# A change to a kernel

A Trainium2 kernel in Tile for eight cores. Each change is traced through the code before it is run; then its result is given, and at the end why.

## The inputs

From the reference program:

~~~python
D_MODEL = 2048
BATCH = 1
SEQ = 256
DEPTH = 2
PLE_DIM = 256
D_FF = 4 * D_MODEL
EPS = 1e-6
SB_HEADS = 8
SB_HEAD_DIM = D_MODEL // (2 * SB_HEADS)
SB_BLOCK = 128
SB_W = SB_HEADS * SB_HEAD_DIM
GLA_HEADS = 8
GLA_DV = D_MODEL // (2 * GLA_HEADS)
GLA_DK = GLA_DV // 2
GLA_GATE_RANK = 16
GLA_TAU = 16.0
GLA_CHUNK = 64
GLA_K = GLA_HEADS * GLA_DK
GLA_V = GLA_HEADS * GLA_DV
AB_SPLITS = [SB_W, 2 * SB_W, 3 * SB_W, 3 * SB_W + GLA_K, 3 * SB_W + 2 * GLA_K,
             3 * SB_W + 2 * GLA_K + GLA_V, 3 * SB_W + 2 * GLA_K + GLA_V + GLA_GATE_RANK]
AB_IN = 3 * SB_W + 2 * GLA_K + 2 * GLA_V + GLA_GATE_RANK
AB_OUT = SB_W + GLA_V
SSD_INNER = 2 * D_MODEL
SSD_HEAD_DIM = 64
SSD_HEADS = SSD_INNER // SSD_HEAD_DIM
SSD_GROUPS = 8
SSD_STATE = 128
SSD_CONV = 4
SSD_CHUNK = 128
SSD_BC = SSD_GROUPS * SSD_STATE
SSD_CONV_DIM = SSD_INNER + 2 * SSD_BC
SSD_IN = SSD_INNER + SSD_CONV_DIM + SSD_HEADS
kernel_name = "hybrid_stickbreak_gla_ssd_block"
F32 = jnp.float32
~~~

The reference program's inputs, by name, type and shape, before any split over the cores:

~~~text
x: bfloat16 [1, 256, 2048]
p: bfloat16 [2, 1, 256, 256]
norm_mix: bfloat16 [2, 2048]
norm_mlp: bfloat16 [2, 2048]
ab_w_in: bfloat16 [1, 2048, 6160]
ab_w_gate_up: bfloat16 [1, 16, 512]
ab_b_gate: bfloat16 [1, 512]
ab_gla_norm: bfloat16 [1, 128]
ab_w_out: bfloat16 [1, 2048, 2048]
ssd_w_in: bfloat16 [1, 2048, 10304]
ssd_conv_w: bfloat16 [1, 4, 6144]
ssd_conv_b: bfloat16 [1, 6144]
ssd_dt_bias: bfloat16 [1, 64]
ssd_a_log: bfloat16 [1, 64]
ssd_d: bfloat16 [1, 64]
ssd_norm: bfloat16 [1, 4096]
ssd_w_out: bfloat16 [1, 4096, 2048]
mlp_w_up: bfloat16 [2, 2048, 8192]
mlp_w_down: bfloat16 [2, 8192, 2048]
ple_w_proj: bfloat16 [2, 256, 2048]
ple_w_gate: bfloat16 [2, 2048, 2048]
final_norm: bfloat16 [2048]
~~~

## The kernel

This version passes the check below. Parts that the changes do not touch are left out, as marked.

~~~python
from contextlib import ExitStack
import concourse.bass as bass
from concourse import mybir
BF = mybir.dt.bfloat16
F32 = mybir.dt.float32
I32 = mybir.dt.int32
AF = mybir.ActivationFunctionType
OP = mybir.AluOpType
AX = mybir.AxisListType
C8 = ("core_a", "core_b", "hbm")
GROUPS = [list(range(8))]
D = 2048
# ... lines 13 to 29 left out
def kernel(tc, ins, outs):
    nc = tc.nc
    V, S, P, T = nc.vector, nc.scalar, nc.gpsimd, nc.tensor
    out = outs[0]
    es = ExitStack()
    with es:
        cp = es.enter_context(tc.tile_pool(name="const", bufs=1))
# ... lines 37 to 40 left out
        pp = es.enter_context(tc.tile_pool(name="psum", bufs=8, space=bass.MemoryType.PSUM))
        def psum(shape, dt=F32):
            return pp.tile(shape, dt, name="ps", tag="ps")
        def bc(ap_, shape):
            return ap_.to_broadcast(shape)
        def rcv_tile(w=256):
            big_ = ap.tile([128, 8 * 258], BF, name="rcv", tag="rcv", bufs=4)
# ... lines 48 to 50 left out
        onesb = cp.tile([128, 128], BF, name="onesb")
        V.memset(onesb[:], 1.0)
        def warm(n):
            ps = psum([128, 4, 128])
            for i in range(n):
                T.matmul(ps[:], lhsT=onesb[:], rhs=bc(onesb[:].unsqueeze(1), [128, 4, 128]), start=True, stop=True)
# ... lines 57 to 75 left out
        def load_blk(shape, tag, src, kstep, cstep, bufs=None, name=None, depth=4, depth2=None):
# ... lines 77 to 82 left out
        def xload(t):
            x_t = ap.tile([128, 8 * 258], BF, name="rcv", tag="rcv", bufs=4)[:, 0:D]
# ... lines 85 to 88 left out
        g0r = cp.tile([32, 128], BF, name="g0r")
# ... lines 90 to 99 left out
        wgu = cp.tile([32, 64], BF, name="wgu")
# ... lines 101 to 107 left out
            sdma(xo_t[:], ins["x"][0, t * 128:(t + 1) * 128, bass.ds(pid * 256, 256)])
            xo.append(xo_t)
        for k in range(0, 16, 8):
            wdma(win[:, k:k + 8, SK:SK + 128], wsrc[:, k:k + 8, bass.ds(pid * 128 + 1024, 128)], 3)
        prm = cp.tile([64, 128], BF, name="prm")
        V.memset(prm[:], 0.0)
        sdma(prm[16:20, :], ins["norm_mlp"].rearrange("l (j p) -> (l j) p", p=128))
        sdma(prm[20:22, :], ins["norm_mix"][1, bass.ds(pid * 256, 256)].rearrange("(j p) -> j p", p=128))
        for k in range(0, 16, 8):
            wdma(win[:, k:k + 8, GO:GO + 128], wsrc[:, k:k + 8, bass.ds(pid * 128 + 5136, 128)], 3)
        sdma(prm[23:27, :], ins["ssd_norm"][0].rearrange("(j p) -> j p", p=128))
        cw = ins["ssd_conv_w"][0]
        for k in range(2):
            sdma(prm[27 + k * 6:31 + k * 6, :], cw[k, bass.ds(pid * 512, 512)].rearrange("(j p) -> j p", p=128))
        for k in range(0, 16, 8):
            wdma(win[:, k:k + 8, SV:SV + 128], wsrc[:, k:k + 8, bass.ds(pid * 128 + 2048, 128)], 3)
        for k in range(2, 4):
            sdma(prm[27 + k * 6:31 + k * 6, :], cw[k, bass.ds(pid * 512, 512)].rearrange("(j p) -> j p", p=128))
        for i in range(2):
            sdma(prm[31 + i:31 + i + 19:6, :], cw[:, bass.ds(pid * 128 + 4096 + 1024 * i, 128)])
        wout = wp.tile([128, 16, 256], BF, name="wout", tag="w8", bufs=4)
        wos = rowsrc(ins["ab_w_out"][0])
        for k in range(0, 8, 4):
            wdma(wout[:, k:k + 4, :], wos[:, k:k + 4, :])
        cbv = ins["ssd_conv_b"][0]
        sdma(prm[51:55, :], cbv[bass.ds(pid * 512, 512)].rearrange("(j p) -> j p", p=128))
        sdma(prm[55:56, :], cbv[bass.ds(pid * 128 + 4096, 128)].rearrange("(j p) -> j p", p=128))
        sdma(prm[56:57, :], cbv[bass.ds(pid * 128 + 5120, 128)].rearrange("(j p) -> j p", p=128))
        for k in range(8, 16, 4):
            wdma(wout[:, k:k + 4, :], wos[:, k:k + 4, :])
        ptw = ap.tile([128, D], BF, name="ptw", tag="payr", bufs=2)
        ptok = ptw[:, 0:1024].rearrange("p (l t c) -> p l t c", l=2, t=2)
        sdma(ptok[:], ins["p"][:, 0].rearrange("l (t q) c -> q l t c", q=128))
        wproj = ptw[:, 1024:2048].rearrange("p (l k c) -> p l k c", l=2, k=2)
        sdma(wproj[:], ins["ple_w_proj"].rearrange("l (k p) c -> p l k c", p=128))
        up = [None, None]
        dn = [None, None]
        wg = [None, None]
        up[0] = wp.tile([128, 16, 1024], BF, name="up", tag="up")
        def load_up0(cs, depth):
            for c in cs:
                for k in range(0, 16, 4):
                    wdma(up[0][:, k:k + 4, c:c + 256], rowsrc(ins["mlp_w_up"][0])[:, k:k + 4, c:c + 256], depth)
        load_up0((0, 256), 4)
        rows_b = cp.tile([128, 24], BF, name="rows_b")
        sdma(rows_b[:, 0:8], ins["ssd_dt_bias"][0].partition_broadcast(128))
        sdma(rows_b[:, 8:16], ins["ssd_a_log"][0].partition_broadcast(128))
        sdma(rows_b[:, 16:24], ins["ssd_d"][0].partition_broadcast(128))
        gfin = cp.tile([128, 256], BF, name="gfin")
        sdma(gfin[:], ins["final_norm"][:].partition_broadcast(128))
        def aff(tile_ap, pattern, cmp, fill, base, cm):
            P.affine_select(out=tile_ap, in_=tile_ap, pattern=pattern, compare_op=cmp, fill=fill, base=base,
                            channel_multiplier=cm)
        identf = cp.tile([128, 128], F32, name="identf")
        P.memset(identf[:], 0.0)
        aff(identf[:], [[-1, 128]], OP.not_equal, 1.0, 0, 1)
        identb = cp.tile([128, 128], BF, name="identb")
        V.tensor_copy(identb[:], identf[:])
        onesf = cp.tile([128, 128], F32, name="onesf")
        V.memset(onesf[:], 1.0)
        neghalf = cp.tile([128, 1], F32, name="neghalf")
        V.memset(neghalf[:], -0.5)
# ... lines 170 to 179 stand in the diff
        V.memset(sgn[0:64, :], 1.0)
        V.memset(sgn[64:128, :], -1.0)
        qsc = cp.tile([128, 1], F32, name="qsc")
        V.memset(qsc[0:64, :], 0.125)
        V.memset(qsc[64:128, :], 1.0)
        ga = a1.tile([32, 256], BF, name="ga", bufs=1)
        V.memset(ga[:], 1.0)
        ke = a1.tile([128, 3, 64], BF, name="ke", bufs=1)
        V.memset(ke[:], 0.0)
        warm(8)
        g0T = cp.tile([128, 32], F32, name="g0T")
        pps = psum([128, 32], BF)
        T.transpose(pps[:, 0:17], g0r[0:17, :], identb[0:17, 0:17])
        V.tensor_copy(g0T[:, 0:17], pps[:, 0:17])
        xT = a1.tile([128, 16, 256], BF, name="xT", bufs=1)
        h = [None, None]
        r0, sss = [], []
        for t in range(2):
            junk = junks[t]
            ss = ap.tile([128, 1], F32, name="ss")
            S.activation(junk[:], xs[t][:], AF.Square, accum_out=ss[:])
            sss.append(ss)
        for t in range(2):
            for q in range(4):
                ps = psum([128, 4, 128], BF)
                for k in range(4):
                    kk = q * 4 + k
                    T.transpose(ps[:, k, :], xs[t][:, kk * 128:(kk + 1) * 128], identb[:])
                if q != 3:
                    V.tensor_tensor(out=xT[:, q * 4:(q + 1) * 4, t * 128:(t + 1) * 128], in0=ps[:],
                                    in1=bc(g0T[:, q * 4:(q + 1) * 4].unsqueeze(2), [128, 4, 128]), op=OP.mult)
                else:
                    for k in range(4):
                        S.activation(xT[:, 12 + k, t * 128:(t + 1) * 128], ps[:, k, :], AF.Copy, scale=g0T[:, 12 + k:13 + k])
        for t in range(2):
            ss = sss[t]
            V.tensor_scalar(out=ss[:], in0=ss[:], scalar1=1.0 / D, scalar2=EPS, op0=OP.mult, op1=OP.add)
            r_ = ap.tile([128, 1], F32, name="r0")
            P.tensor_tensor(out=r_[:], in0=ss[:], in1=neghalf[:], op=OP.pow)
            r0.append(r_)
        big = cp.tile([128, 128], BF, name="big")
        V.tensor_scalar(out=big[:], in0=ge_rc[:], scalar1=1e30, scalar2=None, op0=OP.mult)
        nbig = cp.tile([128, 128], BF, name="nbig")
        V.tensor_scalar(out=nbig[:], in0=ge_rc[:], scalar1=-1e30, scalar2=None, op0=OP.mult)
        lebd = cp.tile([128, 128], F32, name="lebd")
        V.tensor_copy(lebd[:], le_rc[:])
        V.memset(lebd[0:64, 64:128], 0.0)
        gtbd = cp.tile([128, 128], F32, name="gtbd")
        V.tensor_copy(gtbd[:], gt_rc[:])
        V.memset(gtbd[64:128, 0:64], 0.0)
        cumT = cp.tile([128, 128], F32, name="cumT")
        V.tensor_scalar(out=cumT[:], in0=lebd[:], scalar1=-1.0 / 16, scalar2=None, op0=OP.mult)
        sfxT = cp.tile([128, 128], F32, name="sfxT")
        V.tensor_scalar(out=sfxT[:], in0=gtbd[:], scalar1=-1.0 / 16, scalar2=None, op0=OP.mult)
        le8 = cp.tile([128, 128], F32, name="le8")
        V.tensor_scalar(out=le8[:], in0=le_rc[:], scalar1=0.125, scalar2=None, op0=OP.mult)
        turn = {}
        def lane(key, n):
            turn[key] = turn.get(key, -1) + 1
            return f"{key}{turn[key] % n}"
        def gather(t, dst, src):
            with tc.collective(replica_groups=GROUPS, shared_outs=[dst[:]], sems=1, stream=lane(f"m{t}", 4)) as cc:
# ... lines 242 to 254 left out
        def tok_stat(src):
# ... lines 256 to 261 left out
            V.tensor_scalar(out=st[:], in0=ps[:], scalar1=1.0 / D, scalar2=EPS / 8, op0=OP.mult, op1=OP.add)
            return st
        def rsqrt_dg(s):
# ... lines 265 to 267 left out
            V.tensor_scalar(out=y[:].bitcast(I32), in0=s[:].bitcast(I32), scalar1=-0.5, scalar2=1597463007.0, op0=OP.mult, op1=OP.add)
            V.scalar_tensor_tensor(out=u[:], in0=y[:], scalar=s[:], in1=y[:], op0=OP.mult, op1=OP.mult)
            V.scalar_tensor_tensor(out=w[:], in0=u[:], scalar=-10.0 / 3, in1=u[:], op0=OP.add, op1=OP.mult)
            V.scalar_tensor_tensor(out=y[:], in0=w[:], scalar=5.0, in1=y[:], op0=OP.add, op1=OP.mult)
            V.scalar_tensor_tensor(out=u[:], in0=y[:], scalar=s[:], in1=y[:], op0=OP.mult, op1=OP.mult)
            V.scalar_tensor_tensor(out=y[:], in0=u[:], scalar=-64.0 / 3, in1=y[:], op0=OP.add, op1=OP.mult)
# ... lines 274 to 279 left out
        def stat_sum(statg):
            s = ap.tile([128, 1], F32, name="rs_s", bufs=2)
            V.tensor_reduce(out=s[:], in_=statg[:, :, 0], axis=AX.X, op=OP.add)
# ... lines 283 to 319 left out
        for t in range(2):
            T.transpose(psx[0:16, t, :], gl_s[:, t, :], identb[:])
# ... lines 322 to 332 left out
        V.tensor_scalar(out=mm[:], in0=psg[:], scalar1=-40.0, scalar2=None, op0=OP.max)
# ... lines 334 to 350 left out
        V.scalar_tensor_tensor(out=sqT[:], in0=psSQ[:], scalar=sc, in1=rb0[:], op0=OP.mult, op1=OP.mult)
        V.tensor_scalar(out=nsqT[:], in0=sqT[:], scalar1=-1.0, scalar2=None, op0=OP.mult)
# ... lines 353 to 357 left out
        V.scalar_tensor_tensor(out=egr[:], in0=egq[:], scalar=qsc[:], in1=rb0[:], op0=OP.mult, op1=OP.mult)
# ... lines 359 to 361 left out
        V.tensor_tensor(out=qd[:], in0=psq[0:64, :], in1=egr[0:64, :], op=OP.mult)
        ki = a1.tile([64, 256], BF, name="g_ki", bufs=1)
        V.tensor_tensor(out=ki[:], in0=psq[64:128, :], in1=egr[64:128, :], op=OP.mult)
        V.tensor_tensor(out=skT[:], in0=psSK[:], in1=rb0[:], op=OP.mult)
# ... lines 366 to 374 left out
        for i, (q, b) in enumerate(QK):
            T.matmul(zp[:, i, :], lhsT=skT[:, tks[b]], rhs=sqT[:, tks[q]], start=True, stop=(b != q))
            if b == q:
                T.matmul(zp[:, i, :], lhsT=identb[:], rhs=nbig[:], start=False, stop=True)
        sp = a1.tile([128, 3, 128], F32, name="s_sp", bufs=1)
        V.tensor_scalar(out=sp[:], in0=zp[:], scalar1=40.0, scalar2=None, op0=OP.min)
# ... lines 381 to 386 left out
        V.tensor_tensor(out=scT[:], in0=scp[:], in1=bc(lebd[:].unsqueeze(1), V2), op=OP.mult)
        st_b = a1.tile([64, 3, 128], BF, name="g_stb", bufs=1)
        state = None
        for c in range(3):
# ... lines 391 to 393 left out
            else:
                V.scalar_tensor_tensor(out=ns[:], in0=state[:], scalar=egq[0:64, c * 64 + 63:c * 64 + 64],
                                       in1=dst_[0:64, c, :], op0=OP.mult, op1=OP.add)
            S.copy(st_b[:, c, :], ns[:])
            state = ns
        V.tensor_tensor(out=sp[:], in0=zp[:], in1=sp[:], op=OP.max)
# ... lines 400 to 402 left out
        V.tensor_tensor(out=gg[:], in0=psGO[:], in1=rb0[:], op=OP.mult)
        m1 = a1.tile([128, 256], F32, name="go_m", bufs=1)
        V.tensor_scalar(out=m1[:], in0=gg[:], scalar1=-40.0, scalar2=None, op0=OP.max)
# ... lines 406 to 420 left out
        for i, (q, b) in enumerate(QK):
# ... lines 422 to 424 left out
            if b == q:
                T.matmul(cps[:, i, :], lhsT=identb[:], rhs=big[:], start=False, stop=False)
# ... lines 427 to 429 left out
        V.tensor_scalar(out=rr[:], in0=rrp[:], scalar1=1.0 / 128, scalar2=EPS, op0=OP.mult, op1=OP.add)
        S.activation(rr[:], rr[:], AF.Ln)
        S.activation(rr[:], rr[:], AF.Exp, scale=-0.5)
        V.scalar_tensor_tensor(out=m1[:], in0=gg[:], scalar=g0T[:, 16:17], in1=m1[:], op0=OP.mult, op1=OP.mult)
        V.tensor_tensor(out=ogn[:], in0=og[:], in1=rr[:], op=OP.mult)
# ... lines 435 to 462 left out
        prmT = cp.tile([128, 64], F32, name="prmT")
        pps = psum([128, 64], BF)
        T.transpose(pps[:], prm[:], identb[0:64, 0:64])
        V.tensor_copy(prmT[:], pps[:])
        for t in range(2):
            ps = psum([128, 2, 128], BF)
            for j in range(2):
                T.transpose(ps[:, j, :], xo[t][:, j * 128:(j + 1) * 128], identb[:])
# ... lines 471 to 476 left out
        for l in range(2):
            ps = psum([128, 2, 256], BF)
            for t in range(2):
                for k in range(2):
                    T.transpose(ps[:, k, tks[t]], ptok[:, l, t, k * 128:(k + 1) * 128], identb[:])
# ... lines 482 to 484 left out
        hpp = cp.tile([128, 2, 256], F32, name="hpp")
# ... lines 486 to 491 left out
        hppt = cp.tile([128, 2, 256], F32, name="hppt")
# ... lines 493 to 498 left out
        hppg = cp.tile([128, 2, 256], F32, name="hppg")
        for j in range(2):
            V.tensor_scalar(out=hppg[:, j, :], in0=hpp[:, j, :], scalar1=prmT[:, 20 + j:21 + j], scalar2=None, op0=OP.mult)
        def send(t, pay):
            rc = rcv_tile()
            gather(t, rc, pay)
            rcv[t] = rc
# ... lines 506 to 511 left out
        rcv = [None, None]
        stg = [None, None]
        for t in range(2):
# ... lines 515 to 520 left out
            for j in range(2):
                V.scalar_tensor_tensor(out=pay[:, j * 128:(j + 1) * 128], in0=ps[:, j, :], scalar=prmT[:, 16 + j:17 + j],
                                       in1=hgm[t][:, j, :], op0=OP.mult, op1=OP.add)
            send(t, pay)
            hn = ap.tile([128, 2, 128], F32, name="h", tag="h", bufs=4)
            V.tensor_tensor(out=hn[:], in0=ps[:], in1=h[t][:], op=OP.add)
# ... lines 527 to 531 left out
        a2 = es.enter_context(tc.tile_pool(name="ph2", bufs=1, reuse_waits="tile"))
# ... lines 533 to 564 left out
        def up_mm(l, t, b, ms):
            if ms[0] == 0:
                ups[t, b] = psum([128, 4, 128])
            for m in ms:
                mm_ = b * 4 + m
                for k in range(16):
                    T.matmul(ups[t, b][:, m, :], lhsT=up[l][:, k, mm_ * 128:(mm_ + 1) * 128],
                             rhs=rcv[t][:, k // 2, (k % 2) * 128:(k % 2 + 1) * 128], start=(k == 0), stop=(k == 15))
# ... lines 573 to 595 left out
            m = stat_sum(stg[t])
            r = ap.tile([128, 1], F32, name="rs_r", bufs=4)
            V.reciprocal(r[:], m[:])
            return spread_dg(r)
        def r2_mm(t, dg):
            r2[t] = spread_mm(dg)
        def down_all(t, b, ms=(0, 1)):
            if b == 0:
                dps[t] = [psum([128, 128]) for _ in range(2)]
            for m in ms:
                ps = dps[t][m]
                for r in range(8):
                    for q in range(4):
                        T.matmul(ps[:], lhsT=dn[1][:, r * 8 + b * 4 + q, m * 128:(m + 1) * 128],
                                 rhs=segs[t][b][:, r, q * 128:(q + 1) * 128], start=(b == 0 and r == 0 and q == 0),
                                 stop=(b == 1 and r == 7 and q == 3))
        def down_sum(t):
            pay = new_pay()
            ds = ap.tile([128, 2, 128], F32, name="tg", bufs=1)
            for m in range(2):
                V.tensor_tensor(out=ds[:, m, :], in0=dps[t][m][:], in1=r2[t][:], op=OP.mult)
            V.tensor_tensor(out=jf(pay), in0=ds[:], in1=h[t][:], op=OP.add)
            rc = rcv_tile()
            gather(t, rc, pay)
            rcv[t] = rc
            hq_ = ap.tile([128, 2, 128], F32, name="hq")
            V.tensor_tensor(out=hq_[:], in0=ds[:], in1=h[t][:], op=OP.add)
            hq[t] = hq_
        rch, dsh = [None, None], [None, None]
        def down_sum_half(m):
            t = 1
            if m == 0:
                dsh[0] = ap.tile([128, 2, 128], F32, name="tg", bufs=1)
                dsh[1] = new_pay()
                hq[t] = ap.tile([128, 2, 128], F32, name="hq")
                rcv[t] = rcv_tile()
            ds, pay = dsh
            V.tensor_tensor(out=ds[:, m, :], in0=dps[t][m][:], in1=r2[t][:], op=OP.mult)
            V.tensor_tensor(out=pay[:, m * 128:(m + 1) * 128], in0=ds[:, m, :], in1=h[t][:, m, :], op=OP.add)
            gather(t, rcv[t][:, m * 4:m * 4 + 4, :].rearrange("p r f -> p (r f)").rearrange("p (r f) -> p r f", r=8),
                   pay[:, m * 128:(m + 1) * 128])
            V.tensor_tensor(out=hq[t][:, m, :], in0=ds[:, m, :], in1=h[t][:, m, :], op=OP.add)
        def hq_tok(t):
            pst = psum([128, 2, 128])
            for j in range(2):
                T.transpose(pst[:, j, :], hq[t][:, j, :], identf[:])
            hqt = ap.tile([128, 256], F32, name="hqt", tag="h", bufs=4)
            V.tensor_tensor(out=hqt[:], in0=pst[:].rearrange("p j f -> p (j f)"), in1=hppt[:, t, :], op=OP.add)
            hq[t] = hqt
        def mlp_down(l, t, banks):
            if banks[0] == 0:
                payr[t] = ap.tile([128, 8, 256], BF, name="payr", tag="payr", bufs=2)
            pay = payr[t]
            for b in banks:
                ps = psum([128, 4, 128])
                for m in range(4):
                    mm_ = b * 4 + m
                    for k in range(8):
                        T.matmul(ps[:, m, :], lhsT=dn[l][:, k, mm_ * 128:(mm_ + 1) * 128], rhs=act[t][:, k, :],
                                 start=(k == 0), stop=(k == 7))
                V.tensor_tensor(out=pay[:, 2 * b:2 * b + 2, :].rearrange("p s (j f) -> p (s j) f", j=2), in0=ps[:],
                                in1=bc(r2[t][:].unsqueeze(1), [128, 4, 128]), op=OP.mult)
            if banks[-1] == 3:
# ... lines 659 to 664 stand in the diff
                T.matmul(ps[:], lhsT=identb[:], rhs=rcv[t][:, r, :], start=(r == 0), stop=(r == 7))
            pay = ap.tile([128, 258], BF, name="pay", tag="pay", bufs=4)[:, 0:256]
            hv = h[t][:].rearrange("p j f -> p (j f)")
            V.tensor_tensor(out=pay[:], in0=ps[:], in1=hv, op=OP.add)
# ... lines 669 to 674 stand in the diff
            hq[t] = hq_
            hgm[t] = ap.tile([128, 2, 128], F32, name="hgm")
            for j in range(2):
                V.tensor_scalar(out=hgm[t][:, j, :], in0=hq_[:, j, :], scalar1=prmT[:, 20 + j:21 + j], scalar2=None,
                                op0=OP.mult)
        gate_mark = [None]
        def ple_gate(t):
            ps = psum([128, 2, 128])
            for m in range(2):
                for k in range(16):
                    T.matmul(ps[:, m, :], lhsT=wg[0][:, k, m * 128:(m + 1) * 128],
                             rhs=rcv[t][:, k // 2, (k % 2) * 128:(k % 2 + 1) * 128], start=(k == 0), stop=(k == 15))
            th = ap.tile([128, 2, 128], F32, name="th", tag="thrg", bufs=1)
            gate_mark[0] = S.activation(th[:], ps[:], AF.Tanh, scale=0.5)
            pay = new_pay()
            tg = ap.tile([128, 2, 128], F32, name="tg", bufs=1)
            V.tensor_tensor(out=tg[:], in0=th[:], in1=hppg[:, :, tks[t]], op=OP.mult)
            V.tensor_tensor(out=jf(pay[:]), in0=tg[:], in1=hgm[t][:], op=OP.add)
            send(t, pay)
            V.tensor_tensor(out=th[:], in0=th[:], in1=hpp[:, :, tks[t]], op=OP.mult)
            hn = ap.tile([128, 2, 128], F32, name="h", tag="h", bufs=4)
            V.tensor_tensor(out=hn[:], in0=th[:], in1=hq[t][:], op=OP.add)
            h[t] = hn
        warm(3)
        up_mm(0, 0, 0, (0, 1))
        send_stat(1)
        up_mm(0, 0, 0, (2, 3))
        up_ev(0, 0, 0)
        dg0 = r2_dg(0)
        mlp_up(0, 1, 0)
        r2_mm(0, dg0)
        mlp_up(0, 0, 1)
        rowf = cp.tile([128, 24], F32, name="rowf")
        V.tensor_copy(rowf[:], rows_b[:])
        a_neg = cp.tile([128, 8], F32, name="a_neg")
        S.activation(a_neg[:], rowf[:, 8:16], AF.Exp)
        V.tensor_scalar(out=a_neg[:], in0=a_neg[:], scalar1=-1.0, scalar2=None, op0=OP.mult)
        dhalf = cp.tile([128, 8], F32, name="dhalf")
        V.tensor_scalar(out=dhalf[:], in0=rowf[:, 16:24], scalar1=0.5, scalar2=None, op0=OP.mult)
        diag = a2.tile([128, 30, 128], BF, name="diag")
        for i in range(30):
            V.tensor_scalar(out=diag[:, i, :], in0=identb[:], scalar1=prmT[:, 27 + i:28 + i], scalar2=None, op0=OP.mult)
        up_mm(0, 1, 1, (0,))
        mlp_down(0, 0, (0, 1, 2, 3))
        dg1 = r2_dg(1)
        up_mm(0, 1, 1, (1, 2, 3))
# ... lines 721 to 726 stand in the diff
        send_stat(0)
        xcs, dts, das, zss, rhs_ = [None] * 2, [None] * 2, [None] * 2, [None] * 2, [None] * 2
        rst, rbs, xs2s, y2s, yTs = [None] * 2, [None] * 2, [None] * 2, [None] * 2, [None] * 2
        rb_m = [None, None]
        pss_ = [None]
        def fm(t, c0, ps_ap):
            for k in range(16):
                T.matmul(ps_ap, lhsT=ssi[:, k, c0:c0 + 128],
                         rhs=rcv[t][:, k // 2, (k % 2) * 128:(k % 2 + 1) * 128], start=(k == 0), stop=(k == 15))
        def tm(t, rhs, ps_ap):
            for k in range(16):
                T.matmul(ps_ap, lhsT=rcv[t][:, k // 2, (k % 2) * 128:(k % 2 + 1) * 128],
                         rhs=rhs(k), start=(k == 0), stop=(k == 15))
        in_ps = [None, None]
        lws = [None, None]
        def in_x(t):
            psd = psum([128, 512])
            tm(t, lambda k: ssi[:, k, DT:DT + 8], psd[:, 0:8])
            ps = psum([128, 4, 128])
            for i in range(4):
                fm(t, XC + i * 128, ps[:, i, :])
            in_ps[t] = (psd, ps)
        def in_r(t):
            r, dg = rsqrt_dg(stat_sum(stg[t]))
            rst[t] = r
            in_ps[t] += (dg,)
        def in_x2(t):
            psd, ps, dg = in_ps[t]
            r = rst[t]
            rb = spread_mm(dg)
            rbs[t] = rb
            xc = a2.tile([128, 6, 131], BF, name="xc", bufs=2)
            if t == 0:
                V.memset(xc[:, :, 0:3], 0.0)
            V.tensor_tensor(out=xc[:, 0:4, 3:131], in0=ps[:], in1=bc(rb[:].unsqueeze(1), [128, 4, 128]), op=OP.mult)
            xcs[t] = xc
            dx = a2.tile([128, 8], F32, name="dx", bufs=2)
            V.scalar_tensor_tensor(out=dx[:], in0=psd[:, 0:8], scalar=r[:], in1=rowf[:, 0:8], op0=OP.mult, op1=OP.add)
            dts[t] = dx
        def in_dt(t):
            dx = dts[t]
            da_ = a2.tile([128, 8], F32, name="d_abs", bufs=1)
            V.scalar_tensor_tensor(out=da_[:], in0=dx[:], scalar=-1.0, in1=dx[:], op0=OP.mult, op1=OP.max)
            u = a2.tile([128, 8], F32, name="d_u", bufs=1)
            S.activation(u[:], da_[:], AF.Exp, scale=-1.0)
            lw = a2.tile([128, 8], F32, name="d_lw", bufs=1)
            S.activation(lw[:], u[:], AF.Ln, bias=1.0)
            lws[t] = (u, lw)
        def in_dt2(t):
            dx = dts[t]
            u, lw = lws[t]
            w1 = a2.tile([128, 8], F32, name="d_w1", bufs=1)
            V.tensor_scalar(out=w1[:], in0=u[:], scalar1=1.0, scalar2=-1.0, op0=OP.add, op1=OP.add)
            eq = a2.tile([128, 8], F32, name="d_eq", bufs=1)
            V.tensor_scalar(out=eq[:], in0=w1[:], scalar1=0.0, scalar2=None, op0=OP.is_equal)
            V.tensor_tensor(out=w1[:], in0=w1[:], in1=eq[:], op=OP.add)
            rec = a2.tile([128, 8], F32, name="d_rec", bufs=1)
            V.reciprocal(rec[:], w1[:])
            V.tensor_tensor(out=rec[:], in0=rec[:], in1=u[:], op=OP.mult)
            V.tensor_tensor(out=lw[:], in0=lw[:], in1=rec[:], op=OP.mult)
            V.tensor_tensor(out=eq[:], in0=eq[:], in1=u[:], op=OP.mult)
            V.tensor_tensor(out=lw[:], in0=lw[:], in1=eq[:], op=OP.add)
            dt_ = a2.tile([128, 8], F32, name="d_dt", bufs=2)
            V.scalar_tensor_tensor(out=dt_[:], in0=dx[:], scalar=0.0, in1=lw[:], op0=OP.max, op1=OP.add)
            da = a2.tile([128, 8], F32, name="d_da", bufs=2)
            V.tensor_tensor(out=da[:], in0=dt_[:], in1=a_neg[:], op=OP.mult)
            dts[t] = dt_
            das[t] = da
        bcp = [None, None]
        def in_bc(t, between=None):
            ps = psum([128, 2, 128])
            fm(t, BC_, ps[:, 0, :])
            if between is not None:
                between()
            fm(t, CC, ps[:, 1, :])
            bcp[t] = ps
        def in_bc_ev(t):
            xc, rb = xcs[t], rbs[t]
            V.tensor_tensor(out=xc[:, 4:6, 3:131], in0=bcp[t][:], in1=bc(rb[:].unsqueeze(1), [128, 2, 128]), op=OP.mult)
            if t == 1:
                V.tensor_copy(xc[:, :, 0:3], xcs[0][:, :, 128:131])
        pszs = [None, None]
        def in_z(t):
            psz = psum([128, 512])
            tm(t, lambda k: wz[k // 8][:, k % 8, :], psz[:])
            pszs[t] = psz
        def in_z_ev(t):
            psz = pszs[t]
            rh = a2.tile([128, 1], F32, name="rh", bufs=2)
            V.tensor_scalar(out=rh[:], in0=rst[t][:], scalar1=0.5, scalar2=None, op0=OP.mult)
            zt = a2.tile([128, 512], F32, name="zt", tag="f2k", bufs=2)
            S.activation(zt[:], psz[:], AF.Tanh, scale=rh[:])
            zs = a2.tile([128, 512], BF, name="zs", bufs=2)
            V.scalar_tensor_tensor(out=zs[:], in0=zt[:], scalar=1.0, in1=psz[:], op0=OP.add, op1=OP.mult)
            zss[t] = zs
            rhs_[t] = rh
        def conv(t):
            xc = xcs[t]
            xs2 = a2.tile([128, 6, 128], BF, name="xs2", bufs=2)
            for i0, n in ((4, 2), (0, 4)):
                ps = psum([128, 4, 128])
                for i in range(n):
                    for k in range(4):
                        T.matmul(ps[:, i, :], lhsT=diag[:, k * 6 + i0 + i, :], rhs=xc[:, i0 + i, k:k + 128],
                                 start=(k == 0), stop=False)
                    T.matmul(ps[:, i, :], lhsT=diag[:, 24 + i0 + i, :], rhs=onesb[:], start=False, stop=True)
                tn = a2.tile([128, 4, 128], F32, name="c_tn", tag="f2k", bufs=2)
                S.activation(tn[:, 0:n, :], ps[:, 0:n, :], AF.Tanh, scale=0.5)
                V.scalar_tensor_tensor(out=xs2[:, i0:i0 + n, :], in0=tn[:, 0:n, :], scalar=1.0, in1=ps[:, 0:n, :],
# ... lines 836 to 857 stand in the diff
        def ssd_cb(t):
            xs2 = xs2s[t]
            psm = psum([128, 512])
            T.matmul(psm[:, 0:128], lhsT=xs2[:, 4, :], rhs=xs2[:, 5, :], start=True, stop=True)
            pst = psum([128, 4, 128], BF)
            for i in range(4):
                T.transpose(pst[:, i, :], xs2[:, i, :], identb[:])
            xtk = a2.tile([128, 8, 64], BF, name="xtk", bufs=1)
            S.copy(xtk[:].rearrange("p h e -> p (h e)"), pst[:].rearrange("p i f -> p (i f)"))
# ... lines 867 to 873 stand in the diff
        def ssd_cb_ev(t):
            xs2 = xs2s[t]
            psm, xtk, dec = cbp[t]
            cbm = a2.tile([128, 128], BF, name="cbm", bufs=1)
            V.tensor_tensor(out=cbm[:], in0=psm[:, 0:128], in1=le8[:], op=OP.mult)
            cbms[t] = cbm
            xdt = a2.tile([128, 8, 64], BF, name="xdt", bufs=1)
            V.tensor_tensor(out=xdt[:], in0=xtk[:], in1=bc(dts[t][:].unsqueeze(2), [128, 8, 64]), op=OP.mult)
            yd = a2.tile([128, 8, 64], BF, name="yd", bufs=1)
            V.tensor_tensor(out=yd[:], in0=xtk[:], in1=bc(dhalf[:].unsqueeze(2), [128, 8, 64]), op=OP.mult)
            yos = []
            if t == 1:
                pso = psum([128, 8, 64])
                T.matmul(pso[:].rearrange("p h e -> p (h e)"), lhsT=xs2[:, 5, :], rhs=pss_[0][:], start=True, stop=True)
                yo = a2.tile([128, 8, 64], F32, name="yo", tag="f2k", bufs=2)
                V.tensor_tensor(out=yo[:], in0=pso[:], in1=bc(dec[:].unsqueeze(2), [128, 8, 64]), op=OP.mult)
                ydo = a2.tile([128, 8, 64], BF, name="ydo", tag="xtk", bufs=1)
                V.tensor_tensor(out=ydo[:], in0=yd[:], in1=yo[:], op=OP.add)
                yd = ydo
            else:
                xdd = a2.tile([128, 8, 64], BF, name="xdd", tag="xdd", bufs=1)
                V.tensor_tensor(out=xdd[:], in0=xdt[:], in1=bc(dec[:].unsqueeze(2), [128, 8, 64]), op=OP.mult)
                pss_[0] = xdd
            cbs[t] = (xdt, yd)
        def ssd_ee(t):
            ee = ees[t]
            V.tensor_tensor(out=ee[:], in0=ee[:], in1=bc(cbms[t][:].unsqueeze(1), [128, 8, 128]), op=OP.mult)
        def ssd_ym(t):
            xdt, yd = cbs[t]
            ee = ees[t]
            psy = psum([128, 8, 64])
            for hh in range(8):
                T.matmul(psy[:, hh, :], lhsT=ee[:, hh, :], rhs=xdt[:, hh, :], start=True, stop=False)
                T.matmul(psy[:, hh, :], lhsT=identb[:], rhs=yd[:, hh, :], start=False, stop=True)
            y2 = a2.tile([128, 512], BF, name="y2", bufs=1)
            V.scalar_tensor_tensor(out=y2[:], in0=psy[:].rearrange("p h e -> p (h e)"), scalar=rhs_[t][:], in1=zss[t][:],
                                   op0=OP.mult, op1=OP.mult)
            y2s[t] = y2
        def ssd_yf(t):
            y2 = y2s[t]
            psT = psum([128, 4, 128], BF)
            for i in range(4):
                T.transpose(psT[:, i, :], y2[:, i * 128:(i + 1) * 128], identb[:])
            yT = a2.tile([128, 4, 128], BF, name="yT", tag="xtk", bufs=1)
            V.tensor_tensor(out=yT[:], in0=psT[:], in1=bc(prmT[:, 23:27].unsqueeze(2), [128, 4, 128]), op=OP.mult)
            yTs[t] = yT
            sy = ap.tile([128, 1], F32, name="st", bufs=4)
            jy = psum([128, 512])
            S.activation(jy[:], y2[:], AF.Square, scale=1.0 / 64, accum_out=sy[:])
            stg[t] = gather_stat(t, sy)
        def ssd_state():
            psb = psum([128, 128], BF)
# ... lines 926 to 931 stand in the diff
            S.activation(prev[:], pss[:], AF.Copy, scale=0.125)
            pss_[0] = prev
        def ssd_out(t, mid):
            yT = yTs[t]
            pay = ap.tile([128, 8, 256], BF, name="payr", tag="payr", bufs=2)
            for b in range(4):
                ps = psum([128, 4, 128])
                for m in range(4):
                    mm_ = b * 4 + m
                    for k in range(4):
# ... lines 942 to 948 stand in the diff
                if b == 1:
                    mid()
            rc = rcv_tile()
            a2a(t, rc, pay)
            rcv[t] = rc
        rgs, pdg = [None, None], [None, None]
        def ssd_pre(t):
            m = stat_sum(stg[t])
            V.tensor_scalar(out=m[:], in0=m[:], scalar1=EPS, scalar2=None, op0=OP.add)
            _, pdg[t] = rsqrt_dg(m)
        def ssd_pre2(t):
            rb = spread_mm(pdg[t])
            rb_m[t] = rb
            rg = ap.tile([128, 2, 128], F32, name="rg", tag="thrg", bufs=1)
            hgm[t] = ap.tile([128, 2, 128], F32, name="hgm")
            for j in range(2):
                g = prmT[:, 18 + j:19 + j]
                V.tensor_scalar(out=rg[:, j, :], in0=rb[:], scalar1=g, scalar2=None, op0=OP.mult)
                V.tensor_scalar(out=hgm[t][:, j, :], in0=h[t][:, j, :], scalar1=g, scalar2=None, op0=OP.mult)
# ... lines 968 to 976 stand in the diff
            V.tensor_tensor(out=jf(pay[:]), in0=tg[:], in1=hgm[t][:], op=OP.add)
            send(t, pay)
            hn = ap.tile([128, 2, 128], F32, name="h", tag="h", bufs=4)
            V.tensor_tensor(out=hn[:], in0=ps[:], in1=bc(rb[:].unsqueeze(1), [128, 2, 128]), op=OP.mult)
            V.tensor_tensor(out=hn[:], in0=hn[:], in1=h[t][:], op=OP.add)
            h[t] = hn
        in_x(0)
        in_r(0)
        mlp_sum(0, 1)
# ... lines 986 to 995 stand in the diff
        w = wp.tile([128, 64, 256], BF, name="dn", tag="dn")
        src = rowsrc(ins["mlp_w_down"][1, :, bass.ds(pid * 256, 256)])
        for b in range(2):
            for r in range(8):
# ... lines 1000 to 1022 stand in the diff
        ssd_sum(0)
        in_dt2(1)
        seg_dm(1)
        ssd_cb(1)
        in_z(1)
# ... lines 1028 to 1035 stand in the diff
        ssd_ym(1)
        up_mm(1, 0, 0, (2, 3))
        ssd_yf(1)
        up_ev(1, 0, 0)
        up_mm(1, 0, 1, (0,))
        ssd_out(1, lambda: ssd_pre(1))
        send_stat(0)
        up_mm(1, 0, 1, (1, 2))
        ssd_pre2(1)
        up_mm(1, 0, 1, (3,))
        up_ev(1, 0, 1)
        ssd_sum(1)
        dg0 = r2_dg(0)
        down_all(0, 0)
        r2_mm(0, dg0)
        down_all(0, 1)
        down_sum(0)
        send_stat(1)
        mlp_up(1, 1, 0)
        hq_tok(0)
        dg1 = r2_dg(1)
        mlp_up(1, 1, 1)
        r2_mm(1, dg1)
        down_all(1, 0)
        down_all(1, 1, (0,))
        down_sum_half(0)
        down_all(1, 1, (1,))
        down_sum_half(1)
        def ple_last(t):
            ps = psum([128, 256])
            for k in range(16):
                T.matmul(ps[:], lhsT=rcv[t][:, k // 2, (k % 2) * 128:(k % 2 + 1) * 128], rhs=wg[1][:, k, :],
                         start=(k == 0), stop=(k == 15))
            th = ap.tile([128, 256], F32, name="th", tag="thrg", bufs=1)
            S.activation(th[:], ps[:], AF.Tanh, scale=0.5)
            V.tensor_tensor(out=th[:], in0=th[:], in1=hppt[:, t, :], op=OP.mult)
            hn = ap.tile([128, 256], F32, name="hn", tag="h", bufs=4)
            V.tensor_tensor(out=hn[:], in0=th[:], in1=hq[t][:], op=OP.add)
            pay = ap.tile([128, 129], F32, name="payf", tag="pay", bufs=4)
            jy = ap.tile([128, 258], BF, name="pay", tag="pay", bufs=4)[:, 0:256]
            S.activation(jy[:], hn[:], AF.Square, accum_out=pay[:, 128:129])
            V.tensor_tensor(out=pay[:, 0:128].bitcast(BF), in0=hn[:], in1=gfin[:], op=OP.mult)
            rc = ap.tile([128, 8, 129], F32, name="rcf", tag="rcv", bufs=4)
            gather(t, rc, pay)
            return rc
        def finish(t, rc):
            s = ap.tile([128, 1], F32, name="rs_s", bufs=2)
            V.tensor_reduce(out=s[:], in_=rc[:, :, 128], axis=AX.X, op=OP.add)
            V.tensor_scalar(out=s[:], in0=s[:], scalar1=1.0 / D, scalar2=EPS, op0=OP.mult, op1=OP.add)
            r = ap.tile([128, 1], F32, name="rs_r", bufs=4)
            P.tensor_tensor(out=r[:], in0=s[:], in1=neghalf[:], op=OP.pow)
            o = ap.tile([128, 8, 256], BF, name="o", tag="payr", bufs=2)
            for q in range(2):
                V.tensor_scalar(out=o[:, q * 4:q * 4 + 4, :], in0=rc[:, q * 4:q * 4 + 4, 0:128].bitcast(BF), scalar1=r[:], scalar2=None,
                                op0=OP.mult)
                nc.sync.dma_start(out=out[0, t * 128:(t + 1) * 128, q * 1024:(q + 1) * 1024],
                                  in_=o[:, q * 4:q * 4 + 4, :].rearrange("p r f -> p (r f)"))
        def last_parts():
            t = 1
            rc = []
            lhs = lambda k: rcv[t][:, (k % 2) * 4 + k // 4, ((k // 2) % 2) * 128:((k // 2) % 2 + 1) * 128]
            pss = [psum([128, 128]) for _ in range(2)]
            for k in range(0, 16, 2):
                for n in range(2):
                    T.matmul(pss[n][:], lhsT=lhs(k), rhs=wg[1][:, k, n * 128:(n + 1) * 128], start=(k == 0), stop=False)
            for n in range(2):
# ... lines 1102 to 1105 left out
                th = ap.tile([128, 128], F32, name="th2", tag=("thrg", "tg")[n], bufs=1)
# ... lines 1107 to 1109 left out
                V.tensor_tensor(out=hn[:], in0=th[:], in1=hq[t][:, cs], op=OP.add)
# ... lines 1111 to 1114 left out
                r = ap.tile([128, 8, 65], F32, name="rch", tag="rcv", bufs=4)
# ... lines 1116 to 1118 left out
        def finish_parts(rc):
# ... lines 1120 to 1122 left out
            V.tensor_reduce(out=s[:], in_=rc[0][:, :, 64], axis=AX.X, op=OP.add)
            V.tensor_reduce(out=s2[:], in_=rc[1][:, :, 64], axis=AX.X, op=OP.add)
            V.tensor_tensor(out=s[:], in0=s[:], in1=s2[:], op=OP.add)
            V.tensor_scalar(out=s[:], in0=s[:], scalar1=1.0 / D, scalar2=EPS, op0=OP.mult, op1=OP.add)
# ... lines 1127 to 1140 left out
~~~

## The check

Each version is built for the chip and then run in the instruction-level simulator with its race detector on. The run must end, and the outputs must be finite and agree with the reference within bounds. A version can fail by a data race, a semaphore race, a deadlock, NaN or inf, wrong values, a read of memory that it has not written, or a refusal by the build. The simulator fills memory that was never written with NaN and refuses most reads of bytes that still belong to an earlier tile. Tile gives a tile its slot at its first write; tiles of one tag take their slots in the order in which the code first writes them, while other ready work may be reordered; a deadlock over slots is found when the kernel is built.

## Change 1, to the kernel above

~~~diff
--- before.py
+++ after.py
@@ -170,10 +170,10 @@
         ge_rc = cp.tile([128, 128], F32, name="ge_rc")
         P.memset(ge_rc[:], 1.0)
         aff(ge_rc[:], [[-1, 128]], OP.is_ge, 0.0, 0, 1)
-        le_rc = cp.tile([128, 128], F32, name="le_rc")
+        le_rc = cp.tile([128, 128], BF, name="le_rc")
         P.memset(le_rc[:], 1.0)
         aff(le_rc[:], [[1, 128]], OP.is_ge, 0.0, 0, -1)
-        gt_rc = cp.tile([128, 128], F32, name="gt_rc")
+        gt_rc = cp.tile([128, 128], BF, name="gt_rc")
         P.memset(gt_rc[:], 1.0)
         aff(gt_rc[:], [[-1, 128]], OP.is_gt, 0.0, 0, 1)
         sgn = cp.tile([128, 1], F32, name="sgn")
@@ -659,6 +659,7 @@
                 rc = rcv_tile()
                 a2a(t, rc, pay)
                 rcv[t] = rc
+        sps = [None, None]
         def mlp_sum(l, t):
             ps = psum([128, 256])
             for r in range(8):
@@ -669,6 +670,10 @@
             rc = rcv_tile()
             gather(t, rc, pay)
             rcv[t] = rc
+            sps[t] = ps
+        def mlp_sum2(t):
+            ps = sps[t]
+            hv = h[t][:].rearrange("p j f -> p (j f)")
             hq_ = ap.tile([128, 2, 128], F32, name="hq")
             V.tensor_tensor(out=hq_[:].rearrange("p j f -> p (j f)"), in0=ps[:], in1=hv, op=OP.add)
             V.tensor_tensor(out=hq_[:], in0=hq_[:], in1=hpp[:, :, tks[t]], op=OP.add)
@@ -721,6 +726,7 @@
         up_ev(0, 1, 1)
         r2_mm(1, dg1)
         mlp_sum(0, 0)
+        mlp_sum2(0)
         mlp_down(0, 1, (0, 1))
         ple_gate(0)
         mlp_down(0, 1, (2, 3))
@@ -836,22 +842,28 @@
                                        op0=OP.add, op1=OP.mult)
             xs2s[t] = xs2
         ees, cbs = [None, None], [None, None]
-        dms = [None, None]
+        dms, dhs = [None, None], [None, None]
         def seg_dm(t):
             da = das[t]
             dms[t] = []
+            dh = a2.tile([128, 2, 8], BF, name="dh", bufs=1)
+            V.tensor_copy(dh[:, 0, :], da[:])
+            V.tensor_tensor(out=dh[:, 1, :], in0=da[:], in1=dh[:, 0, :], op=OP.subtract)
             for b in range(2):
-                dm = a2.tile([128, 4, 128], F32, name="dm", tag="f2k", bufs=2)
-                V.tensor_tensor(out=dm[:], in0=bc(gt_rc[:].unsqueeze(1), [128, 4, 128]),
-                                in1=bc(da[:, b * 4:b * 4 + 4].unsqueeze(2), [128, 4, 128]), op=OP.mult)
+                dm = a2.tile([128, 2, 4, 128], BF, name="dm", tag="f2k", bufs=2)
+                for p in range(2):
+                    V.tensor_tensor(out=dm[:, p], in0=bc(gt_rc[:].unsqueeze(1), [128, 4, 128]),
+                                    in1=bc(dh[:, p, b * 4:b * 4 + 4].unsqueeze(2), [128, 4, 128]), op=OP.mult)
                 dms[t].append(dm)
+            dhs[t] = dh
         def seg_mm(t):
             ee = a2.tile([128, 8, 128], BF, name="ee", bufs=1)
             for b in range(2):
                 dm = dms[t][b]
                 ps = psum([128, 4, 128])
                 for i in range(4):
-                    T.matmul(ps[:, i, :], lhsT=dm[:, i, :], rhs=le_rc[:], start=True, stop=True)
+                    for p in range(2):
+                        T.matmul(ps[:, i, :], lhsT=dm[:, p, i, :], rhs=le_rc[:], start=(p == 0), stop=(p == 1))
                 S.activation(ee[:, b * 4:b * 4 + 4, :], ps[:], AF.Exp)
             ees[t] = ee
         cbp, cbms = [None, None], [None, None]
@@ -867,7 +879,8 @@
             cbp[t] = (psm, xtk)
         def ssd_dec(t):
             psd = psum([128, 8])
-            T.matmul(psd[:], lhsT=(gt_rc if t == 0 else le_rc)[:], rhs=das[t][:], start=True, stop=True)
+            for p in range(2):
+                T.matmul(psd[:], lhsT=(gt_rc if t == 0 else le_rc)[:], rhs=dhs[t][:, p, :], start=(p == 0), stop=(p == 1))
             dec = a2.tile([128, 8], F32, name="dec", bufs=1)
             S.activation(dec[:], psd[:], AF.Exp)
             cbp[t] += (dec,)
@@ -926,6 +939,8 @@
             T.transpose(psb[:], xs2s[0][:, 4, :], identb[:])
             btk = a2.tile([128, 128], BF, name="btk", bufs=1)
             S.copy(btk[:], psb[:])
+            return btk
+        def ssd_state2(btk):
             pss = psum([128, 512])
             T.matmul(pss[:], lhsT=btk[:], rhs=pss_[0][:].rearrange("p h e -> p (h e)"), start=True, stop=True)
             prev = a2.tile([128, 512], BF, name="prev", tag="xdd", bufs=1)
@@ -942,7 +957,7 @@
                         T.matmul(ps[:, m, :], lhsT=wso[k // 2][:, k % 2, mm_ * 128:(mm_ + 1) * 128], rhs=yT[:, k, :],
                                  start=(k == 0), stop=(k == 3))
                 dst = pay[:, 2 * b:2 * b + 2, :].rearrange("p s (j f) -> p (s j) f", j=2)
-                if b % 2 == 0:
+                if b != 1:
                     S.copy(dst, ps[:])
                 else:
                     V.tensor_copy(dst, ps[:])
@@ -968,9 +983,13 @@
             rgs[t] = rg
         def ssd_sum(t):
             rb = rb_m[t]
-            ps = psum([128, 2, 128])
-            for r in range(8):
-                T.matmul(ps[:].rearrange("p j f -> p (j f)"), lhsT=identb[:], rhs=rcv[t][:, r, :], start=(r == 0), stop=(r == 7))
+            if t == 0:
+                ps = psum([128, 2, 128])
+                for r in range(8):
+                    T.matmul(ps[:].rearrange("p j f -> p (j f)"), lhsT=identb[:], rhs=rcv[t][:, r, :], start=(r == 0), stop=(r == 7))
+            else:
+                ps = ap.tile([128, 2, 128], F32, name="dsum", tag="thrg", bufs=1)
+                V.tensor_reduce(out=ps[:].rearrange("p j f -> p (j f)"), in_=rcv[t].rearrange("p r f -> p f r"), axis=AX.X, op=OP.add)
             pay = new_pay()
             tg = ap.tile([128, 2, 128], F32, name="tg", bufs=1)
             V.tensor_tensor(out=tg[:], in0=ps[:], in1=rgs[t][:], op=OP.mult)
@@ -986,10 +1005,12 @@
         in_x2(0)
         in_bc(0)
         in_bc_ev(0)
+        in_dt(0)
+        mlp_sum2(1)
+        in_dt2(0)
         conv(0)
+        seg_dm(0)
         ple_gate(1)
-        in_dt(0)
-        in_dt2(0)
         gate_on[0] = gate_mark[0]
         load_wso()
         up[1] = load_blk([128, 16, 1024], "up", rowsrc(ins["mlp_w_up"][1]), 4, 256, depth=3)
@@ -1000,23 +1021,23 @@
                 k = r * 8 + b * 4
                 wdma(w[:, k:k + 4, :], src[:, k:k + 4, :], 3)
         dn[1] = w
-        seg_dm(0)
         ssd_cb(0)
         in_z(0)
         send_stat(1)
         ssd_dec(0)
         ssd_cb_ev(0)
         seg_mm(0)
+        ssd_ee(0)
         in_z_ev(0)
-        ssd_ee(0)
         in_x(1)
         in_r(1)
         ssd_ym(0)
         in_bc(1, between=lambda: ssd_yf(0))
         in_x2(1)
         in_bc_ev(1)
+        btk = ssd_state()
         ssd_out(0, lambda: ssd_pre(0))
-        ssd_state()
+        ssd_state2(btk)
         conv(1)
         ssd_pre2(0)
         in_dt(1)
@@ -1028,8 +1049,8 @@
         ssd_dec(1)
         ssd_cb_ev(1)
         seg_mm(1)
+        ssd_ee(1)
         in_z_ev(1)
-        ssd_ee(1)
         gx[0] = wp.tile([128, 3, 2 * D], BF, name="gx", tag="W1")
         wg[1] = load_blk([128, 16, 256], "w8", rowsrc(ins["ple_w_gate"][1]), 4, 256, bufs=4, name="wg", depth=2)
         up_mm(1, 0, 0, (0, 1))
~~~

### Trace

1. Hunks in order.
- le_rc and gt_rc become BF; ge_rc stays F32.
- mlp_sum splits: the PSUM tile is kept in `sps[t]`, and mlp_sum2 makes hq and hgm.
- mlp_sum2(0) is called directly after mlp_sum(0, 0).
- seg_dm gains `dh` [128,2,8] BF (bufs=1), and dm becomes [128,2,4,128] BF under tag "f2k". seg_mm and ssd_dec accumulate two matmuls.
- ssd_state splits and returns btk.
- ssd_out copies banks 0, 2 and 3 on ScalarE.
- ssd_sum(1) replaces eight matmuls with a VectorE reduction into `dsum`, tag "thrg", bufs=1.
- Call order: in_dt, mlp_sum2(1), in_dt2 and seg_dm move earlier; ssd_ee goes before in_z_ev; ssd_state goes before ssd_out(0).

2. BF masks. The printed readers are `V.tensor_copy(lebd[:], le_rc[:])`, the same copy for gtbd, `le8`, seg_dm, seg_mm and ssd_dec. The values 0 and 1 are exact in bf16, and the VectorE readers convert to F32 outputs. In seg_mm both operands are BF, and in ssd_dec both are BF too. Lines 406 to 424 are left out, so a matmul there that names these masks cannot be seen. Nothing printed is broken.

3. Does the hi/lo split lose the sum? `dh[:, 0, :]` holds bf16(da), and `dh[:, 1, :]` holds bf16(da - hi). The pair leaves a relative error near 2^-17. Each dm plane is a 0/1 mask times a bf16 value, so it is exact. The two planes are added in fp32 PSUM. The values hold.

4. PSUM groups in seg_mm. For i=0, p=0 starts and p=1 adds; then i=1 starts, and so on to i=3. A start clears bits over the bank, as the Trainium skill's PSUM page states, but not data. Group 0 is complete when group 1 starts, so no open group is cut. In ssd_dec one group of two writes psd[:, 0:8]. Both are sound.

5. Tag "f2k" with two slots. The old dm was 4*128*4 = 2048 bytes; the new one is 2*4*128*2 = 2048 bytes.
For t=0, conv(0) writes tn twice and is done with both; seg_dm(0) writes dm twice; ssd_cb_ev(0) takes no yo; seg_mm(0) reads both dm tiles; then in_z_ev(0) writes zt.
For t=1, seg_dm(1) fills both slots, and yo in ssd_cb_ev(1) must wait for the b=0 matmuls of seg_mm(1). Those read dm and le_rc, not yo, and seg_mm's Exp does not read it either. ssd_ee(1) reads cbm, which precedes yo. This wait can be met.

6. `dh` with one slot. dh(0) is read last by ssd_dec(0). seg_dm(1) comes after that call and rewrites it. ssd_dec(1) then reads dh(1). No cycle arises.

7. mlp_sum split. For t=1, mlp_sum(0, 1) leaves a PSUM tile live across in_x2(0) and in_bc(0). The live tiles there are psd, the in_x ps, sps[1], a spread tile and the in_bc ps: five of eight banks on the printed code. h[1] is replaced only in ple_gate(1), which follows mlp_sum2(1), so `hv` is the same h. hq[1] and hgm[1] are written before ple_gate(1) reads them. Closed by the call order.

8. in_dt(0) needs dts[0] from in_x2(0), called before. seg_dm(0) needs das[0] from in_dt2(0), also before. conv(0) needs both in_x2 and in_bc_ev, also before. Each producer stands ahead of its reader.

9. ssd_state: `T.transpose(psb[:], xs2s[0][:, 4, :], identb[:])` needs conv(0) only. ssd_state2 reads xdd through pss_[0], then prev takes the "xdd" slot. prev's write depends on pss, whose matmul is xdd's last reader; the slot is free by then. ssd_out's extra ScalarE copy goes PSUM to SBUF in BF, which is legal.

10. ssd_sum(1): is the slot of `dsum` free at its first write? List the "thrg" tiles, all bufs=1 in pool ap: th in ple_gate, rg in ssd_pre2, dsum here, then th in ple_last. Near the end the calls are `ssd_pre2(1)`, `up_mm(1, 0, 1, (3,))`, `up_ev(1, 0, 1)`, `ssd_sum(1)`.
ssd_pre2(1) runs `rg = ap.tile([128, 2, 128], F32, name="rg", tag="thrg", bufs=1)`, writes rg[:, 0] and rg[:, 1], and ends with `rgs[t] = rg`. The one slot now belongs to rg(1).

11. Follow ssd_sum(1). Its first write to dsum is `V.tensor_reduce(out=ps[:]...)`, and it needs the slot that rg(1) holds. rg(1) is released after all its accessors, and its last accessor is `V.tensor_tensor(out=tg[:], in0=ps[:], in1=rgs[t][:], op=OP.mult)`. In that line ps is dsum, so the multiply waits for the reduction. The reduction waits for the release of rg, and the release waits for the multiply. The cycle is closed inside a single call and no schedule breaks it.
For t=0 the PSUM branch is kept, so rg(0) is read with a PSUM ps and freed before ssd_pre2(1) writes rg(1). Only t=1 is affected.

12. Could rg and dsum avoid sharing? Both come from `ap`, both carry tag "thrg", and both state bufs=1. No second slot exists. In the old code ps lay in PSUM under tag "ps", so the cycle was absent.

13. Remaining points in that branch. The reduction reads rcv[1], received by ssd_out(1), with r moved innermost for AX.X; the output is F32, with 256 results per partition. The operand is SBUF BF, legal for VectorE. rcv_tile's return line is left out, so whether its result takes `.rearrange` directly is not visible; other code slices it as an access pattern. The later `hn` multiply also reads dsum, now in SBUF, which is legal.

14. Weighing. Steps 2 to 9 yield no printed fault. Steps 10 to 12 give a slot cycle that is certain on every schedule and is met while the kernel is built, before any value is computed. The forecast is a deadlock over the "thrg" slot, between rg(1) and dsum.

Verdict before the run: it deadlocks (chance of passing: 3 in 100).

### Result

The version deadlocked.

~~~text
concourse.bass_interp.DeadlockException: Deadlock detected!
Tile dsum_2692 (needed by I-2693, InstTensorReduce from kernel.py::992) is waiting for a slot of tag 'thrg' of pool 'act' (bufs=1); all of that tag's slots are held by rg_2663.
If the tiles on a line above must be live at the same time, raise bufs= for their tag or give some of them another tag.
Core 0, ins I-2696, InstTensorTensor from kernel.py::995 deadlocked waiting for instruction I-2693, InstTensorReduce from kernel.py::992 to complete in instruction I-2696
Core 0, ins I-2697, InstTensorTensor from kernel.py::996 deadlocked waiting for instruction I-2696, InstTensorTensor from kernel.py::995 to complete in instruction I-2697
Core 0, ins I-2701, InstRemoteDMABroadcastHostgenTriggerAnt from kernel.py::242 deadlocked waiting for instruction I-2697, InstTensorTensor from kernel.py::996 to complete in instruction I-2701
Core 0, ins I-2702, InstRemoteWaitInc from kernel.py::243 deadlocked waiting for instruction I-2701, InstRemoteDMABroadcastHostgenTriggerAnt from kernel.py::242 to complete in instruction I-2702
Core 0, ins I-2704, InstTensorTensor from kernel.py::999 deadlocked waiting for instruction I-2693, InstTensorReduce from kernel.py::992 to complete in instruction I-2704
Core 0, ins I-2704, InstTensorTensor from kernel.py::999 deadlocked waiting for instruction I-2697, InstTensorTensor from kernel.py::996 to start in instruction I-2704
Core 0, ins I-2705, InstTensorTensor from kernel.py::1000 deadlocked waiting for instruction I-2704, InstTensorTensor from kernel.py::999 to complete in instruction I-2705
Core 0, ins I-2707, InstTensorReduce from kernel.py::282 deadlocked waiting for instruction I-2705, InstTensorTensor from kernel.py::1000 to start in instruction I-2707
Core 0, ins I-2709, InstReciprocal from kernel.py::598 deadlocked waiting for instruction I-2707, InstTensorReduce from kernel.py::282 to complete in instruction I-2709
Core 0, ins I-2711, 
~~~

## Trying a fix

Steps 10 to 12 found it: `dsum_2692`, first written by the reduction I-2693, waits for the `thrg` slot of `rg_2663`, whose last reader I-2696 waits for I-2693. `dsum` needs another slot; `f2k` has two of 2048 bytes, idle by then.

~~~diff
--- before.py
+++ after.py
@@ -989,5 +989,5 @@
                     T.matmul(ps[:].rearrange("p j f -> p (j f)"), lhsT=identb[:], rhs=rcv[t][:, r, :], start=(r == 0), stop=(r == 7))
             else:
-                ps = ap.tile([128, 2, 128], F32, name="dsum", tag="thrg", bufs=1)
+                ps = a2.tile([128, 2, 128], F32, name="dsum", tag="f2k", bufs=2)
                 V.tensor_reduce(out=ps[:].rearrange("p j f -> p (j f)"), in_=rcv[t].rearrange("p r f -> p f r"), axis=AX.X, op=OP.add)
             pay = new_pay()
~~~

The last `f2k` tiles before `dsum` are `yo` and `zt` of t=1, both with readers that precede `ssd_sum(1)` and need nothing from it, so a slot comes free. The 1024 bytes fit a 2048-byte slot, adding no space, and `rg` keeps `thrg` alone. The remaining risk is a fault after this point that the deadlock hid, such as in the strided read of `rcv[t]`; the same sums and the unchanged order make that unlikely. Chance of passing: 88 in 100.

The patched version passed the check.

The run confirms that with `dsum` out of "thrg" the kernel ends and its outputs pass; the patched version was not run on a chip. The patch cures the fault: the reduction's slot no longer depends on `rg`'s reader. It keeps the whole change. `dsum` now waits instead for an earlier "f2k" holder, whose readers need nothing of `ssd_sum(1)`. A tag of its own in `ap` would also separate them, but its 1024 bytes per partition are more than the open pools leave free of SBUF's about 208 KiB.

## Why change 1 failed

The rule that decides the case comes from the code and the message: a tile that is read together with the holder of a one-slot tag cannot take that slot. That the release of `rg` waits for the multiply is not named in the message; it is read from the code.

Before the change `ssd_sum` used `psum` for both values of t, so the sum lay under tag "ps" and `rg` was alone in "thrg" when the multiply read both.

On a chip. The build stops while the instructions are being ordered, so no program exists and nothing reaches a chip.

The trace in hindsight. The forecast was right. Step 11 decided it, with steps 10 and 12 supplying the shared slot.

Four side statements are false. Step 1 lists mlp_sum2(1) among the calls that "move earlier"; its work stood inside `mlp_sum(0, 1)`, ahead of `in_x2(0)`, and now runs after `in_dt(0)`, so it moves later. Step 2 says that "the VectorE readers convert to F32 outputs"; seg_dm is one of those readers and now writes dm in BF, which step 3 shows to be exact. Step 7 says "h[1] is replaced only in ple_gate(1)"; `ssd_sum(1)` also ends with `h[t] = hn`, though later than mlp_sum2(1), so the closure stands. Step 10's list of "thrg" tiles ends with "then th in ple_last"; `last_parts` also puts `th2` there for n = 0.

Steps 2 and 13 left doubts to left-out lines. The patched version keeps the BF masks and `rcv[t].rearrange`, so its run settles both for the check. The trace named no second fault, and the run showed none.

To carry over. When a tile is put under an existing one-slot tag, list the earlier tiles of that tag that still have reads or writes to come at its first write. If one of those accesses waits for the new tile, directly or through other instructions, the slot can never be freed.
